# A change to a kernel

A Trainium2 kernel in Tile for eight cores. Each change is traced through the code before it is run; then its result is given, and at the end why.

## The inputs

From the reference program:

~~~python
D_MODEL = 2048
BATCH = 1
SEQ = 256
DEPTH = 1
GRID_W = 64
CTX_LEN = 256
N_MIXERS = 4
ALPHA = (2.0 * DEPTH) ** 0.25
BETA = (8.0 * DEPTH) ** -0.25
Q_BLOCK = 128
ROPE_THETA = 10000.0
LN_EPS = 1e-6
RMS_EPS = 1e-6
N_MOD = 6
HEAD_DIM = 128
GQA_HEADS = D_MODEL // HEAD_DIM
GQA_KV_HEADS = GQA_HEADS // 4
GQA_GROUP = GQA_HEADS // GQA_KV_HEADS
GQA_QKV = (GQA_HEADS + 2 * GQA_KV_HEADS) * HEAD_DIM
DIFF_HEADS = D_MODEL // (2 * HEAD_DIM)
POOL_WINDOWS = (2, 4, 8, 16)
POOL_GROUP = D_MODEL // len(POOL_WINDOWS)
N_GROUPS = 4
EXPERTS_PER_GROUP = 4
N_EXPERTS = N_GROUPS * EXPERTS_PER_GROUP
TOP_K = 2
EXPERT_FF = 3 * D_MODEL // 8
kernel_name = "hybrid_interleaved_diffusion_trunk"
_drawn_inputs = setup_float32
def setup_float32(seed: int = 0) -> dict:
    key = jax.random.key(0)
    ks = iter(jax.random.split(key, 32))
    d, L = D_MODEL, DEPTH
    nA, nB, nC, nD = _n_uses(0), _n_uses(1), _n_uses(2), _n_uses(3)
    def nrm(shape, std):
        return jax.random.normal(next(ks), shape, jnp.float32) * std
    return {
        'x': nrm((BATCH, SEQ, d), 1.0),
        'c': nrm((BATCH, d), 1.0),
        'ctx': nrm((BATCH, CTX_LEN, d), 1.0),
        'c_ctx': nrm((d,), 1.0),
        'mod_w': nrm((L, d, N_MOD * d), 0.5 * d ** -0.5),
        'mod_b': nrm((L, N_MOD * d), 0.02),
        'ln_g': 1.0 + nrm((L, 2, d), 0.05),
        'ln_b': nrm((L, 2, d), 0.02),
        'rt_grp_w': nrm((L, d, N_GROUPS), d ** -0.5),
        'rt_grp_b': nrm((L, N_GROUPS), 0.01),
        'rt_exp_w': nrm((L, d, N_EXPERTS), d ** -0.5),
        'rt_exp_b': nrm((L, N_EXPERTS), 0.01),
        'ex_w_gate': nrm((L, N_EXPERTS, d, EXPERT_FF), d ** -0.5),
        'ex_w_up': nrm((L, N_EXPERTS, d, EXPERT_FF), d ** -0.5),
        'ex_w_down': nrm((L, N_EXPERTS, EXPERT_FF, d), BETA * EXPERT_FF ** -0.5),
        'conv_in_w': nrm((nA, d, 3 * d), d ** -0.5),
        'conv_w': nrm((nA, 3, d), 3 ** -0.5),
        'conv_out_w': nrm((nA, d, d), BETA * d ** -0.5),
        'pool_w': nrm((nB, len(POOL_WINDOWS), POOL_GROUP, POOL_GROUP), BETA * POOL_GROUP ** -0.5),
        'pool_scale': 1.0 + nrm((nB, d), 0.1),
        'gqa_qkv_w': nrm((nC, d, GQA_QKV), d ** -0.5),
        'gqa_qk_norm': 1.0 + nrm((nC, 2, HEAD_DIM), 0.05),
        'gqa_out_w': nrm((nC, GQA_HEADS * HEAD_DIM, d), BETA * d ** -0.5),
        'diff_qkv_w': nrm((nD, d, 3 * d), d ** -0.5),
        'diff_lambda': nrm((nD, 4, HEAD_DIM), 0.1),
        'diff_subln': 1.0 + nrm((nD, 2 * HEAD_DIM), 0.05),
        'diff_out_w': nrm((nD, d, d), BETA * d ** -0.5),
    }
def setup_float32(seed=0):
    import zlib
    import numpy as np
    out = dict(_drawn_inputs(seed))
    spreads = {}
    factors = {'mod_b': 3.306, 'rt_grp_b': 64.0, 'rt_exp_b': 46.954}
    for name, (base, spread) in spreads.items():
        noise = np.random.default_rng([zlib.crc32(name.encode()), seed]).standard_normal(out[name].shape)
        drawn = base * np.exp(spread * noise) if base else spread * noise
        out[name] = __import__('jax').numpy.asarray(drawn.astype(out[name].dtype))
    for name, factor in factors.items():
        out[name] = (out[name] * factor).astype(out[name].dtype)
    return out
def setup_inputs():
    return {k: jnp.asarray(v).astype(jnp.bfloat16) for k, v in setup_float32(0).items()}
~~~

## The kernel

This version passes the check below. Parts that the changes do not touch are left out, as marked.

~~~python
from concourse import bass, mybir
ALPHA = 2.0 ** 0.25
EPS = 1e-6
ACT = mybir.ActivationFunctionType
ALU = mybir.AluOpType
AX = mybir.AxisListType
BF = mybir.dt.bfloat16
F32 = mybir.dt.float32
U32 = mybir.dt.uint32
CORES = ("core_a", "core_b", "hbm")
G = [list(range(8))]
KB = 1024
E = mybir.EngineType
ENG = (E.PE, E.DVE, E.Activation, E.Pool, E.SP)
def input_shard_spec():
    return {
        "c": (None, CORES),
        "mod_w": (None, CORES, None),
        "conv_w": (None, None, CORES),
        "conv_out_w": (None, CORES, None),
        "ex_w_gate": (None, CORES, None, None),
        "ex_w_up": (None, CORES, None, None),
        "ex_w_down": (None, CORES, None, None),
    }
def kernel(tc, ins, outs):
    nc = tc.nc
    out = outs[0]
    with (
        tc.sbuf_pool(name="big", bufs=1) as big,
        tc.sbuf_pool(name="sb", bufs=1) as sb,
        tc.psum_pool(name="ps", bufs=1) as psp,
        tc.manual_schedule(engines=set(ENG)),
    ):
        last = []
        def follow(d, before):
            tc.add_manual_dep(
                d.ins,
                before.ins.name,
                mybir.DependencyInfo(mybir.DependencyClass.Sync, mybir.DependencyReason.DATA),
                reason="pace",
            )
        def load(dst, src, after=()):
            n = dst.shape[1] // 2
            for h in (slice(0, n), slice(n, 2 * n)):
                d = nc.sync.dma_start(out=dst[:, h], in_=src[:, h])
                if len(last) >= 3:
                    follow(d, last[-3])
                for i in after:
                    follow(d, i)
                after = ()
                last.append(d)
        def at(name, shape, dt, kb):
            return big.tile(shape, dt, name=name, offset=int(kb * KB))
        allp_a = sb.tile([128, 8, 32], F32, name="allp_a")
        allp_b = sb.tile([128, 8, 32], F32, name="allp_b")
        allp_d = sb.tile([128, 8, 16], F32, name="allp_d")
        allp_c = sb.tile([128, 8, 16], F32, name="allp_c")
        recvb = sb.tile([128, 8, 16, 32], BF, name="recvb")
        h2a = sb.tile([128, 2, 2048], BF, name="h2a")
        comba = sb.tile([128, 2, 16], F32, name="comba")
        hgy = sb.tile([128, 8, 512], BF, name="hgy")
        send = sb.tile([128, 8, 16, 32], BF, name="send")
        x_sb = at("x_sb", [128, 2, 2048], BF, 0)
        m01 = [at(f"m01_{a}", [128, 4096], BF, 8 + 8 * a) for a in range(2)]
        win = [at(f"win{i}", [128, 16, 256], BF, 24 + 8 * i) for i in range(3)]
        wout = at("wout", [128, 2, 2048], BF, 136)
        rtg = at("rtg", [16, 128, 4], BF, 72)
        rte = at("rte", [16, 128, 16], BF, 73)
        gc = [at(f"gc{h}", [128, 256], F32, 80 + h) for h in range(2)]
        u = [at(f"u{h}", [128, 258], F32, 82 + 1.5 * h) for h in range(2)]
        y = at("y", [128, 2, 256], BF, 85)
        mrest = {i: at(f"m{i}", [128, 2, 2048], BF, kb) for i, kb in ((2, 144), (3, 152), (4, 72), (5, 80))}
        xT = at("xT", [128, 4096], BF, 48)
        hT = at("hT", [128, 4096], BF, 56)
        z1 = at("z1", [128, 16, 32], F32, 64)
        xn1 = at("xn1", [128, 16, 32], F32, 66)
        tmp1 = at("tmp1", [128, 16, 32], F32, 68)
        zz1 = at("zz1", [128, 16, 64], BF, 70)
        xTv = xT[:].rearrange("p (d t) -> p d t", d=16)
        hTv = hT[:].rearrange("p (d t) -> p d t", d=16)
        wg, wu, wd = {}, {}, {}
        for e, base in ((0, 88), (1, 0)):
            for f in range(3):
                wg[e, f] = at(f"wg{e}{f}", [128, 16, 256], BF, base + 16 * f)
                wu[e, f] = at(f"wu{e}{f}", [128, 16, 256], BF, base + 16 * f + 8)
            for q in range(4):
                wd[e, q] = at(f"wd{e}{q}", [128, 6, 512], BF, base + 48 + 6 * q)
        diag_g = at("diag_g", [128, 16, 128], BF, 72)
        Rr = at("Rr", [128, 2048], BF, 76)
        yg0 = at("yg0", [128, 2048], BF, 80)
        yg1 = [at(f"yg1_{i}", [128, 512], BF, 84 + i) for i in range(2)]
        acts = [at(f"act{f}", [128, 128], BF, 86 + 0.25 * f) for f in range(6)]
        rows1 = sb.tile([128, 128], BF, name="rows1")
        rows2 = sb.tile([128, 128], BF, name="rows2")
        nc.vector.memset(rows1[:], 0.0)
        nc.gpsimd.memset(rows2[:], 0.0)
        nc.scalar.dma_start(out=rows1[96:98, :], in_=ins["c"][0, :].rearrange("(a p) -> a p", p=128))
        nc.scalar.dma_start(out=rows1[0:96, :], in_=ins["mod_b"][0, :].rearrange("(a p) -> a p", p=128))
# ... lines 99 to 103 left out
        rtb = sb.tile([1, 20], BF, name="rtb")
# ... lines 105 to 109 left out
        pid_sp = nc.sync.partition_id()
        def load_win(i):
            load(
                win[i][:],
                ins["conv_in_w"][0, :, bass.ds(pid_sp * 256 + i * 2048, 256)].rearrange("(a p) f -> p a f", p=128),
            )
        def load_mod(i):
            load(mrest[i][:], ins["mod_w"][0, :, i * 2048 : (i + 1) * 2048].rearrange("(a p) f -> p a f", p=128))
        def load_g(e, f, after=()):
            load(wg[e, f][:], ins["ex_w_gate"][0, e, :, f * 256 : (f + 1) * 256].rearrange("(a p) f -> p a f", p=128), after)
        def load_u(e, f, after=()):
            load(wu[e, f][:], ins["ex_w_up"][0, e, :, f * 256 : (f + 1) * 256].rearrange("(a p) f -> p a f", p=128), after)
        def load_gu(e, f, after=()):
            load_g(e, f, after)
            load_u(e, f)
        def load_d(e, q):
            load(wd[e, q][:], ins["ex_w_down"][0, e, :, q * 512 : (q + 1) * 512].rearrange("(a p) f -> p a f", p=128))
        load_win(1)
# ... lines 128 to 132 left out
        ident = sb.tile([128, 128], BF, name="ident")
        upper = sb.tile([128, 128], BF, name="upper")
        ones = sb.tile([128, 128], BF, name="ones")
# ... lines 136 to 142 left out
        dmask = sb.tile([128, 32], F32, name="dmask")
        nc.vector.tensor_reduce(out=dmask[:], in_=ident[:].rearrange("p (q t) -> p t q", q=4), axis=AX.X, op=ALU.add)
        mean_w = sb.tile([128, 128], BF, name="mean_w")
        nc.vector.memset(mean_w[:], 1.0 / 2048)
        iota = sb.tile([128, 128], F32, name="iota")
        nc.gpsimd.iota(iota[:], pattern=[[1, 128]], base=0, channel_multiplier=0, allow_small_or_imprecise_dtypes=True)
        epst = sb.tile([128, 1], F32, name="epst")
        nc.gpsimd.memset(epst[:], EPS / ALPHA**2)
        junk = sb.tile([128, 4], F32, name="junk")
        pid_v = nc.vector.partition_id()
        pt = psp.tile([128, 128], BF, name="pt", tag="p0")
        nc.tensor.transpose(pt[:], rows1[:], ident[:])
        cols1 = sb.tile([128, 128], F32, name="cols1")
        nc.vector.tensor_copy(cols1[:], pt[:])
        s_act = sb.tile([128, 2], BF, name="s_act")
        nc.scalar.activation(s_act[:], cols1[:, 96:98], ACT.Silu)
        pt2 = psp.tile([128, 128], BF, name="pt2", tag="p1")
        nc.tensor.transpose(pt2[:], rows2[:], ident[:])
        cols2 = sb.tile([128, 128], F32, name="cols2")
# ... lines 162 to 167 left out
        ) as cc:
            sems = list(cc.sems)
            def gemv(ps, col, lhs):
                for a in range(2):
                    nc.tensor.matmul(ps[:, col : col + 1], lhsT=lhs(a), rhs=s_act[:, a : a + 1], start=(a == 0), stop=(a == 1))
            def scatter(src, dst, d0, d1):
                recv = sems.pop()
                inc = cc.remote_dma_broadcast_einops(
                    dst[:, :, d0:d1, :].rearrange("p r d t -> p r (d t)"),
                    src[:, :, d0:d1, :].rearrange("p r d t -> p r (d t)"),
                    remote_sem=recv,
                    rearrange="R p S f -> S p R f",
                )
                return recv, inc
            def send_mod(ps, n, name, allp):
                part = sb.tile([128, n], F32, name=f"part_{name}")
                nc.vector.tensor_copy(part[:], ps)
                recv = sems.pop()
                inc = cc.remote_dma_broadcast_einops(allp[:], part[:], remote_sem=recv, repeat="R p f -> S p R f")
                return recv, inc
            def recv_mod(h, n, name, bias, allp):
                res = sb.tile([128, n], F32, name=f"mod_{name}")
                cc.wait_inc(*h, acquire=[allp[:]])
                nc.vector.tensor_reduce(out=res[:], in_=allp[:].rearrange("p r f -> p f r"), axis=AX.X, op=ALU.add)
                nc.vector.tensor_tensor(out=res[:], in0=res[:], in1=bias, op=ALU.add)
                return res
            pm = psp.tile([128, 32], F32, name="pm", tag="p2")
# ... lines 195 to 197 left out
            rtw = sb.tile([128, 20, 16], BF, name="rtw")
            prt = psp.tile([128, 20, 16], BF, name="prt", tag="p6")
# ... lines 200 to 205 left out
            for k in range(8):
                px = psp.tile([128, 2, 256], BF, name=f"px{k}", tag=f"p{3 + k % 4}")
# ... lines 208 to 217 left out
            sc1 = sb.tile([128, 16], F32, name="sc1")
# ... lines 219 to 228 left out
            AB = xT[:, 0:1040].rearrange("p (d m) -> p d m", d=16)
# ... lines 230 to 232 left out
            for n, i in enumerate((1, 2, 0)):
                for h in range(2):
                    pc = psp.tile([128, 256], F32, name=f"pc{i}{h}", tag=f"p{2 * n + h}")
# ... lines 236 to 239 left out
                    if n == 1 and h == 0:
                        pm2 = psp.tile([128, 16], F32, name="pm2", tag="p7")
# ... lines 242 to 249 left out
                    elif i == 2:
                        nc.vector.tensor_tensor(out=u[h][:, 1:257], in0=pc[:], in1=gc[h][:], op=ALU.mult)
                        cw = [cols1[:, 98 + 2 * k + h : 99 + 2 * k + h] for k in range(3)]
                        nc.vector.tensor_scalar(gc[h][:], u[h][:, 0:256], cw[0], None, ALU.mult)
                        for k in (1, 2):
# ... lines 255 to 259 left out
            for k in range(8):
                po = psp.tile([128, 2, 256], F32, name=f"po{k}", tag=f"p{k % 7}")
# ... lines 262 to 269 left out
                for j in range(2):
# ... lines 271 to 273 left out
                    else:
                        nc.scalar.activation(dst[:, j], src[:, j], ACT.Copy, scale=m2[:, d : d + 1])
                    if k % 4 == 3 and j:
                        gate = ev
                if k == 3:
                    h_o = [scatter(send, recvb, 0, 8)]
                    pm34 = psp.tile([128, 32], F32, name="pm34", tag="p7")
                    for i in (3, 4):
                        for j in range(16):
                            gemv(pm34, (i - 3) * 16 + j, lambda a: mrest[i][:, a, j * 128 : (j + 1) * 128])
                    hb = send_mod(pm34[:], 32, "b", allp_b)
            h_o.append(scatter(send, recvb, 8, 16))
            load_u(0, 0, (gate,))
            load_gu(0, 1)
            load_mod(5)
            mod34 = recv_mod(hb, 32, "b", cols1[:, 48:80], allp_b)
            m3, m4 = mod34[:, 0:16], mod34[:, 16:32]
            A2 = sb.tile([128, 16], F32, name="A2")
            B2 = sb.tile([128, 16], F32, name="B2")
            nc.vector.scalar_tensor_tensor(out=A2[:], in0=m4, scalar=1.0, in1=g1, op0=ALU.add, op1=ALU.mult)
            nc.vector.scalar_tensor_tensor(out=B2[:], in0=m4, scalar=1.0, in1=b1, op0=ALU.add, op1=ALU.mult)
            nc.vector.tensor_tensor(out=B2[:], in0=B2[:], in1=m3, op=ALU.add)
            diag_a = xT[:, 2048:4096].rearrange("p (d m) -> p d m", d=16)
            R1 = hT[0:65, 2048:4096]
            nc.vector.tensor_copy(AB[:, :, 0], A2[:])
            nc.vector.tensor_copy(AB[:, :, 64], B2[:])
            for q in range(4):
                pR = psp.tile([65, 512], F32, name=f"pR{q}", tag=("p2", "p3", "p4", "p6")[q])
                for j in range(4):
                    nc.tensor.matmul(pR[:, j * 128 : (j + 1) * 128], lhsT=AB[:, 4 * q + j, :], rhs=ident[:], start=True, stop=True)
                if q % 2:
                    nc.vector.tensor_copy(R1[:, q * 512 : (q + 1) * 512], pR[:])
                else:
                    nc.scalar.copy(R1[:, q * 512 : (q + 1) * 512], pR[:])
            lgx = sb.tile([32, 16], F32, name="lgx")
            nc.gpsimd.memset(lgx[:], -3.0e38)
            for d in range(16):
                if d % 2:
                    nc.scalar.activation(diag_a[:, d, :], ident[:], ACT.Copy, scale=A2[:, d : d + 1])
                else:
                    nc.vector.tensor_scalar(diag_a[:, d, :], ident[:], A2[:, d : d + 1], None, ALU.mult)
            wAB = at("wAB", [128, 16, 41], F32, 66)
            ones_f = sb.tile([128, 32], F32, name="ones_f")
            nc.gpsimd.memset(ones_f[:], 1.0)
            nc.gpsimd.memset(wAB[:], 1.0 / 2048)
            rtwv = rtw[:].rearrange("p e d -> p d e")
            nc.gpsimd.tensor_tensor(out=wAB[:, :, 0:20], in0=rtwv, in1=A2[:].unsqueeze(2).broadcast_to([128, 16, 20]), op=ALU.mult)
            nc.gpsimd.tensor_tensor(out=wAB[:, :, 21:41], in0=rtwv, in1=B2[:].unsqueeze(2).broadcast_to([128, 16, 20]), op=ALU.mult)
            nc.scalar.activation(junk[:, 0:1], epst[:], ACT.Sqrt)
            def bc_t(v):
                return v.unsqueeze(2).broadcast_to([128, 16, 32])
            def bc_d(v):
                return v.unsqueeze(1).broadcast_to([128, 16, 32])
            pst = psp.tile([128, 64], F32, name="pst", tag="p1")
            pyt = [psp.tile([128, 256], F32, name=f"pyt{h}", tag=f"p{2 + h}") for h in range(2)]
            plg = psp.tile([32, 21], F32, name="plg", tag="p6")
            pz = [psp.tile([128, 256], F32, name=f"pz1{h}", tag=("p0", "p5")[h]) for h in range(2)]
            for h in range(2):
                sl = slice(8 * h, 8 * h + 8)
                cc.wait_inc(*h_o[h], acquire=[recvb[:, :, sl, :]])
                nc.tensor.matmul(pz[h][:], lhsT=ident[:], rhs=xo[:, sl, :].rearrange("p d t -> p (d t)"), start=True, stop=False)
                for r in range(8):
                    nc.tensor.matmul(
                        pz[h][:], lhsT=ident[:], rhs=recvb[:, r, sl, :].rearrange("p d t -> p (d t)"), start=False, stop=(r == 7)
                    )
                zv = pz[h][:].rearrange("p (d t) -> p d t", t=32)
                nc.scalar.copy(zz1[:, sl, 0:32], zv)
                nc.scalar.activation(zz1[:, sl, 32:64], zv, ACT.Square)
                nc.vector.tensor_copy(z1[:, sl, :], zv)
                if h == 0:
                    psa = psp.tile([32, 41], F32, name="psa", tag="p7")
                    for d in range(16):
                        nc.tensor.matmul(psa[:], lhsT=ones_f[:], rhs=wAB[:, d, :], start=(d == 0), stop=False, skip_group_check=True)
                    nc.tensor.matmul(
                        psa[:, 21:41], lhsT=ones[0:1, 0:32], rhs=rtb[:], start=False, stop=True, skip_group_check=True
                    )
                    sab = sb.tile([32, 41], F32, name="sab")
                    nc.vector.tensor_copy(sab[:], psa[:])
            for h in range(2):
                for d in range(8 * h, 8 * h + 8):
                    nc.tensor.matmul(pst[:], lhsT=mean_w[:], rhs=zz1[:, d, :], start=(d == 0), stop=(d == 15), skip_group_check=True)
                for d in range(8 * h, 8 * h + 8):
                    q, j = d // 4, d % 4
                    nc.tensor.matmul(
                        pyt[j // 2][32 * q : 32 * q + 32, (j % 2) * 128 : (j % 2 + 1) * 128], lhsT=zz1[:, d, 0:32], rhs=diag_a[:, d, :],
                        start=(j % 2 == 0), stop=False, tile_position=(0, 32 * q), skip_group_check=True,
                    )
            mu = sb.tile([128, 32], F32, name="mu")
            var = sb.tile([128, 32], F32, name="var")
            L1 = sb.tile([128, 32], BF, name="L1")
            rs1 = sb.tile([128, 1], F32, name="rs1")
            stdm = sb.tile([128, 32], F32, name="stdm")
# ... lines 366 to 368 left out
            nc.vector.tensor_scalar(var[:], var[:], 0.0, None, ALU.max)
            nc.scalar.activation(var[:], var[:], ACT.Sqrt, bias=epst[:])
            nc.vector.tensor_copy(L1[64:128, :], var[64:128, :])
            for h in range(2):
                for q in range(4):
                    nc.tensor.matmul(
                        pyt[h][32 * q : 32 * q + 32, :], lhsT=L1[0:65, :], rhs=R1[:, q * 512 + h * 256 : q * 512 + h * 256 + 256],
                        start=False, stop=True, tile_position=(0, 32 * q), skip_group_check=True,
                    )
            for d in range(16):
                nc.tensor.matmul(plg[:], lhsT=z1[:, d, :], rhs=wAB[:, d, 0:21], start=(d == 0), stop=(d == 15))
            nc.vector.tensor_tensor(out=stdm[:], in0=var[:], in1=dmask[:], op=ALU.mult)
            nc.vector.tensor_reduce(out=rs1[:], in_=stdm[:], axis=AX.X, op=ALU.add)
            nc.vector.reciprocal(rs1[:], rs1[:])
            h2t = hT[:, 0:512]
            nc.vector.tensor_scalar(h2t[:, 0:256], pyt[0][:], rs1[:], None, ALU.mult)
            nc.scalar.activation(h2t[:, 256:512], pyt[1][:], ACT.Copy, scale=rs1[:])
            nc.scalar.activation(junk[:, 1:2], epst[:], ACT.Silu)
            recv = sems.pop()
            inc = 0
            for q in range(4):
                for t in range(2):
                    inc += cc.remote_dma_broadcast_einops(
                        h2a[:, t, q * 512 : (q + 1) * 512], h2t[32 * q + 16 * t : 32 * q + 16 * t + 16, :], remote_sem=recv,
                        repeat="R p f -> S (R p) f",
                    )
            h_h2a = recv, inc
            pm5 = psp.tile([128, 16], F32, name="pm5", tag="p7")
            for j in range(16):
                gemv(pm5, j, lambda a: mrest[5][:, a, j * 128 : (j + 1) * 128])
            def warm(after, n):
                pw = psp.tile([128, 512], F32, name=f"pw_{after.ins.name}", tag="p7")
                for i in range(n):
                    mm = nc.tensor.matmul(pw[:], lhsT=ident[:], rhs=yg0[:, 0:512], start=True, stop=True)
                    if i == 0:
                        follow(mm, after)
            nc.gpsimd.memset(yg0[:], 0.0)
            pr = sb.tile([32, 20], F32, name="pr")
            nmu = sb.tile([32, 1], F32, name="nmu")
            nc.vector.scalar_tensor_tensor(out=nmu[:], in0=plg[:, 20:21], scalar=-1.0, in1=rs1[0:32, :], op0=ALU.mult, op1=ALU.mult)
            nc.vector.scalar_tensor_tensor(out=pr[:], in0=sab[:, 0:20], scalar=nmu[:], in1=sab[:, 21:41], op0=ALU.mult, op1=ALU.add)
            nc.vector.scalar_tensor_tensor(out=pr[:], in0=plg[:, 0:20], scalar=rs1[0:32, :], in1=pr[:], op0=ALU.mult, op1=ALU.add)
            nc.vector.tensor_copy(lgx[:, 0:4], pr[:, 0:4])
            mx = sb.tile([32, 8], F32, name="mx")
            ix = sb.tile([32, 8], U32, name="ix")
            ixf = sb.tile([32, 8], F32, name="ixf")
# ... lines 415 to 417 left out
            oh = sb.tile([32, 4], F32, name="oh")
            nc.vector.tensor_scalar(oh[:], iota[0:32, 0:4], ixf[:, 0:1], None, ALU.is_equal)
            nmx = sb.tile([32, 1], F32, name="nmx")
            nc.vector.tensor_scalar(nmx[:], mx[:, 0:1], -0.5, None, ALU.mult)
            th = sb.tile([32, 4], F32, name="th")
            nc.scalar.activation(th[:], lgx[:, 0:4], ACT.Tanh, bias=nmx[:], scale=0.5)
            lsel = sb.tile([32, 4, 4], F32, name="lsel")
# ... lines 425 to 428 left out
            mx2 = sb.tile([32, 8], F32, name="mx2")
            ix2 = sb.tile([32, 8], U32, name="ix2")
            ixf2 = sb.tile([32, 8], F32, name="ixf2")
            im = nc.vector.max(out=mx2[:], in_=lgx[:, 8:16])
            warm(im, 5)
            df = sb.tile([32, 1], F32, name="df")
            nc.vector.tensor_tensor(out=df[:], in0=mx2[:, 0:1], in1=mx2[:, 1:2], op=ALU.subtract)
            t2 = sb.tile([32, 1], F32, name="t2")
# ... lines 437 to 439 left out
            den = sb.tile([32, 4], F32, name="den")
            nc.vector.tensor_scalar(den[:], th[:], -1.0, 1.0, ALU.mult, ALU.add)
            nc.vector.reciprocal(den[:], den[:])
            pe = sb.tile([32, 4], F32, name="pe")
            nc.vector.scalar_tensor_tensor(out=pe[:], in0=th[:], scalar=1.0, in1=den[:], op0=ALU.add, op1=ALU.mult)
            pgs = sb.tile([32, 1], F32, name="pgs")
            nc.vector.tensor_reduce(out=pgs[:], in_=pe[:], axis=AX.X, op=ALU.add)
            nc.vector.reciprocal(pgs[:], pgs[:])
            w12 = sb.tile([32, 2], F32, name="w12")
# ... lines 449 to 451 left out
            wsel = sb.tile([32, 4], F32, name="wsel")
            wsel2 = sb.tile([32, 4], F32, name="wsel2")
# ... lines 454 to 456 left out
            comb = sb.tile([32, 4, 4], F32, name="comb")
            gate = nc.vector.tensor_tensor(
                out=comb[:], in0=oh[:].unsqueeze(2).broadcast_to([32, 4, 4]), in1=wsel[:].unsqueeze(1).broadcast_to([32, 4, 4]), op=ALU.mult
            )
            recv = sems.pop()
            inc = 0
            for t in range(2):
                inc += cc.remote_dma_broadcast_einops(
                    comba[:, t, :], comb[16 * t : 16 * t + 16].rearrange("p a b -> p (a b)"), remote_sem=recv, repeat="R p f -> S (R p) f"
                )
            hc = send_mod(pm5[:], 16, "c", allp_c)
            cc.wait_inc(*h_h2a, acquire=[h2a[:]])
            cc.wait_inc(recv, inc, acquire=[comba[:]])
            x2hi = sb.tile([128, 16, 32], BF, name="x2hi")
            x2lo = sb.tile([128, 16, 32], BF, name="x2lo")
            rsr = sb.tile([128, 32], F32, name="rsr")
            nc.vector.reciprocal(rsr[:], var[:])
            nc.vector.tensor_copy(mu[:], pst[:, 0:32])
            nc.gpsimd.tensor_tensor(out=xn1[:], in0=z1[:], in1=bc_d(mu[:]), op=ALU.subtract)
            nc.gpsimd.tensor_tensor(out=xn1[:], in0=xn1[:], in1=bc_d(rsr[:]), op=ALU.mult)
            nc.gpsimd.tensor_tensor(out=tmp1[:], in0=xn1[:], in1=bc_t(g1), op=ALU.mult)
            nc.gpsimd.tensor_tensor(out=tmp1[:], in0=tmp1[:], in1=bc_t(b1), op=ALU.add)
            nc.gpsimd.tensor_copy(x2hi[:], tmp1[:])
            nc.gpsimd.tensor_tensor(out=x2lo[:], in0=tmp1[:], in1=x2hi[:], op=ALU.subtract)
            load_gu(0, 2, (gate,))
            for q in range(4):
# ... lines 483 to 485 left out
            for q in range(4):
                load_d(1, q)
            nc.gpsimd.memset(Rr[:], 0.0)
            for d in range(16):
                nc.gpsimd.tensor_scalar(diag_g[:, d, :], ident[:], g2[:, d : d + 1], None, ALU.mult)
            cwt = sb.tile([128, 2, 2], F32, name="cwt")
            nc.vector.tensor_copy(cwt[:], comba[:, :, bass.ds(pid_v * 2, 2)])
            msk = sb.tile([128, 2, 2], BF, name="msk")
            nc.vector.tensor_scalar(msk[:], cwt[:], 0.0, None, ALU.is_gt)
            ppos = psp.tile([128, 2, 2], F32, name="ppos", tag="p5")
            nc.tensor.matmul(ppos[:, 0, :], lhsT=upper[:], rhs=msk[:, 0, :], start=True, stop=True)
            nc.tensor.matmul(ppos[:, 1, :], lhsT=ones[:], rhs=msk[:, 0, :], start=True, stop=False)
            nc.tensor.matmul(ppos[:, 1, :], lhsT=upper[:], rhs=msk[:, 1, :], start=False, stop=True)
            posm = sb.tile([128, 2, 2], F32, name="posm")
            nc.vector.tensor_scalar(posm[:], cwt[:], 0.0, -10000.0, ALU.is_gt, ALU.mult)
            nc.vector.scalar_tensor_tensor(out=posm[:], in0=posm[:], scalar=10000.0, in1=ppos[:], op0=ALU.add, op1=ALU.add)
            S = sb.tile([128, 2, 2, 128], BF, name="S")
            Sw = h2a[:, 1, 0:512].rearrange("p (t e c) -> p t e c", t=2, e=2)
            SwT = [sb.tile([128, 256], BF, name=f"SwT{e}") for e in range(2)]
            hg = hgy[:].rearrange("p r f -> p (r f)").rearrange("p (e d c) -> p e d c", e=2, d=16)
            def dispatch():
                for t in range(2):
                    for e in range(2):
                        nc.vector.tensor_scalar(S[:, t, e, :], iota[:], posm[:, t, e : e + 1], None, ALU.is_equal)
                for d2 in range(8):
                    pg = psp.tile([128, 2, 2, 128], F32, name=f"pgat{d2}", tag=f"p{d2 % 4}")
                    for j in range(2):
                        d = 2 * d2 + j
                        for t in range(2):
                            nc.tensor.matmul(
                                pg[:, j], lhsT=h2a[:, t, d * 128 : (d + 1) * 128], rhs=S[:, t], start=(t == 0), stop=(t == 1)
                            )
                    dst = hg[:, :, 2 * d2 : 2 * d2 + 2, :].rearrange("p e d c -> p d e c")
                    if d2 % 2:
                        nc.vector.tensor_copy(dst, pg[:])
                    else:
                        nc.scalar.copy(dst, pg[:])
            def weigh(transpose):
                for e in range(2):
                    if transpose:
                        ps = psp.tile([128, 256], BF, name=f"psw{e}", tag=f"p{e}")
                        for t in range(2):
                            nc.tensor.transpose(ps[:, t * 128 : (t + 1) * 128], Sw[:, t, e, :], ident[:])
                        nc.vector.tensor_copy(SwT[e][:], ps[:])
                    else:
                        for t in range(2):
                            nc.vector.tensor_scalar(
                                Sw[:, t, e, :], iota[:], posm[:, t, e : e + 1], cwt[:, t, e : e + 1], ALU.is_equal, ALU.mult
                            )
            def gate_up(e, middle=None):
                for f in range(6):
                    if middle and f in (1, 3):
                        middle(f == 3)
                    pgu = psp.tile([128, 2, 128], F32, name=f"pgu{e}{f}", tag=f"p{4 + f % 2}")
                    for i, w in enumerate((wg, wu)):
                        for k in range(16):
                            nc.tensor.matmul(
                                pgu[:, i, :], lhsT=w[e, f // 2][:, k, (f % 2) * 128 : (f % 2 + 1) * 128], rhs=hg[:, e, k, :],
                                start=(k == 0), stop=(k == 15),
                            )
                    sg = sb.tile([128, 128], F32, name="sg", tag="sg", bufs=2)
                    nc.scalar.activation(sg[:], pgu[:, 0, :], ACT.Silu)
                    nc.vector.tensor_tensor(out=acts[f][:], in0=sg[:], in1=pgu[:, 1, :], op=ALU.mult)
            def down(e, q, dst):
                for h in range(2):
                    pd = psp.tile([128, 256], F32, name=f"pd{e}{q}{h}", tag=f"p{6 + h}")
                    for f in range(6):
                        nc.tensor.matmul(
                            pd[:], lhsT=acts[f][:], rhs=wd[e, q][:, f, h * 256 : (h + 1) * 256], start=(f == 0), stop=(f == 5)
                        )
                    if h:
                        nc.scalar.copy(dst[:, 256:512], pd[:])
                    else:
                        nc.vector.tensor_copy(dst[:, 0:256], pd[:])
            dispatch()
            gate_up(0, weigh)
            for q in range(4):
                down(0, q, yg0[:, q * 512 : (q + 1) * 512])
            mod5 = recv_mod(hc, 16, "c", cols1[:, 80:96], allp_c)
            nc.vector.tensor_scalar(mod5[:], mod5[:], 1.0 / ALPHA, None, ALU.mult)
            nc.scalar.dma_start(out=Rr[0:1, :], in_=ins["ln_g"][0, 1:2, :])
            nc.scalar.dma_start(out=Rr[64:65, :], in_=ins["ln_b"][0, 1:2, :])
            gate_up(1)
            nc.scalar.activation(junk[:, 2:3], acts[5][:, 0:1], ACT.Sqrt, bias=epst[:], scale=0.0)
            zz = h2a[:, 0, 0:1024].rearrange("p (d f) -> p d f", d=16)
            st = psp.tile([128, 2, 32], F32, name="st", tag="p1")
            yps = [psp.tile([128, 256], F32, name=f"yps{h}", tag=f"p{4 * h}") for h in range(2)]
            def combine(q):
                for h in range(2):
                    pc = psp.tile([128, 2, 256], F32, name=f"pcm{q}{h}", tag=f"p{2 + h}")
                    for j in range(2):
                        jj = 2 * h + j
                        d = 4 * q + jj
                        nc.tensor.matmul(pc[:, j, :], lhsT=yg0[:, d * 128 : (d + 1) * 128], rhs=SwT[0][:], start=True, stop=False)
                        nc.tensor.matmul(
                            pc[:, j, :], lhsT=yg1[q % 2][:, jj * 128 : (jj + 1) * 128], rhs=SwT[1][:], start=False, stop=True
                        )
                    for j in range(2):
                        d = 4 * q + 2 * h + j
                        dst = send[:, :, d, :].rearrange("p r (t q) -> p t r q", t=2)
                        src = pc[:, j, :].rearrange("p (t r q) -> p t r q", t=2, q=16)
                        if h:
                            nc.vector.tensor_scalar(dst, src, mod5[:, d : d + 1], None, ALU.mult)
                        else:
                            nc.scalar.activation(dst, src, ACT.Copy, scale=mod5[:, d : d + 1])
                return scatter(send, recvb, 4 * q, 4 * q + 4)
            def reduce_piece(q):
                cc.wait_inc(*hq[q], acquire=[recvb[:, :, 4 * q : 4 * q + 4, :]])
                pzq = psp.tile([128, 128], F32, name=f"pz{q}", tag="p5")
                sl = slice(4 * q, 4 * q + 4)
                for n, part in enumerate((x2hi[:, sl, :], x2lo[:, sl, :])):
                    nc.tensor.matmul(pzq[:], lhsT=ident[:], rhs=part.rearrange("p d t -> p (d t)"), start=(n == 0), stop=False)
                for r in range(8):
                    nc.tensor.matmul(
                        pzq[:], lhsT=ident[:], rhs=recvb[:, r, sl, :].rearrange("p d t -> p (d t)"), start=False, stop=(r == 7)
                    )
                zv = pzq[:].rearrange("p (d t) -> p d t", t=32)
                nc.scalar.copy(zz[:, sl, 0:32], zv)
                nc.scalar.activation(zz[:, sl, 32:64], zv, ACT.Square)
            def stat_piece(q):
                for d in range(4 * q, 4 * q + 4):
                    first, lastd = d == 0, d == 15
                    nc.tensor.matmul(
                        st[:], lhsT=mean_w[:], rhs=zz[:, d, :].rearrange("p (a t) -> p a t", a=2), start=first, stop=lastd,
                        skip_group_check=True,
                    )
                for j in range(4):
                    nc.tensor.matmul(
                        yps[j // 2][32 * q : 32 * q + 32, (j % 2) * 128 : (j % 2 + 1) * 128], lhsT=zz[:, 4 * q + j, 0:32],
                        rhs=diag_g[:, 4 * q + j, :], start=(j % 2 == 0), stop=False, tile_position=(0, 32 * q), skip_group_check=True,
                    )
            hq = {}
            down(1, 0, yg1[0])
            for q in range(4):
                if q < 3:
                    down(1, q + 1, yg1[(q + 1) % 2])
                if q > 1:
                    stat_piece(q - 2)
                hq[q] = combine(q)
                if q:
                    reduce_piece(q - 1)
            stat_piece(2)
            reduce_piece(3)
            stat_piece(3)
            musq = sb.tile([128, 32], F32, name="musq")
            vr = sb.tile([128, 32], F32, name="vr")
            rstd = sb.tile([128, 1], F32, name="rstd")
            L = sb.tile([128, 32], BF, name="L")
            nc.scalar.activation(musq[:], st[:, 0, :], ACT.Square)
            nc.vector.tensor_tensor(out=vr[:], in0=st[:, 1, :], in1=musq[:], op=ALU.subtract)
            nc.vector.tensor_scalar(vr[:], vr[:], 0.0, None, ALU.max)
            nc.scalar.activation(vr[:], vr[:], ACT.Sqrt, bias=epst[:])
            nc.vector.tensor_scalar(L[0:64, :], st[0:64, 0, :], -1.0, None, ALU.mult)
            nc.vector.tensor_copy(L[64:128, :], vr[64:128, :])
# ... lines 640 to 642 left out
            for h in range(2):
                for q in range(4):
                    nc.tensor.matmul(
                        yps[h][32 * q : 32 * q + 32, :], lhsT=L[0:65, :], rhs=Rr[0:65, q * 512 + h * 256 : q * 512 + h * 256 + 256],
                        start=False, stop=True, tile_position=(0, 32 * q), skip_group_check=True,
                    )
            yo = h2a[:, 0, 1024:1536].rearrange("p (h f) -> p h f", h=2)
            ya = hgy[:].rearrange("p r f -> p (r f)").rearrange("p (h r f) -> p h r f", h=2, r=8)
            ov = out[0, :, :].rearrange("(r t) (q h f) -> h q t r f", t=32, q=4, h=2)
            nc.vector.tensor_scalar(yo[:, 0, :], yps[0][:], rstd[:], None, ALU.mult)
            nc.scalar.activation(yo[:, 1, :], yps[1][:], ACT.Copy, scale=rstd[:])
            ho = []
            for h in range(2):
                recv = sems.pop()
                inc = cc.remote_dma_broadcast_einops(ya[:, h], yo[:, h, :], remote_sem=recv, repeat="R p f -> S p R f")
                ho.append((recv, inc))
            for h in range(2):
                cc.wait_inc(*ho[h], acquire=[ya[:, h]])
                for q in range(4):
                    (nc.sync, nc.scalar)[q % 2].dma_start(out=ov[h, q], in_=ya[32 * q : 32 * q + 32, h])
~~~

## The check

Each version is built for the chip and then run in the instruction-level simulator with its race detector on. The run must end, and the outputs must be finite and agree with the reference within bounds. A version can fail by a data race, a semaphore race, a deadlock, NaN or inf, wrong values, a read of memory that it has not written, or a refusal by the build. The simulator fills memory that was never written with NaN and refuses most reads of bytes that still belong to an earlier tile. Tile gives a tile its slot at its first write; tiles of one tag take their slots in the order in which the code first writes them, while other ready work may be reordered; a deadlock over slots is found when the kernel is built.

## Change 1, to the kernel above

~~~diff
--- before.py
+++ after.py
@@ -56,7 +56,8 @@
         allp_d = sb.tile([128, 8, 16], F32, name="allp_d")
         allp_c = sb.tile([128, 8, 16], F32, name="allp_c")
         recvb = sb.tile([128, 8, 16, 32], BF, name="recvb")
-        h2a = sb.tile([128, 2, 2048], BF, name="h2a")
+        h2a = sb.tile([128, 8, 512], BF, name="h2a")
+        h2f = h2a[:].rearrange("p k f -> p (k f)")
         comba = sb.tile([128, 2, 16], F32, name="comba")
         hgy = sb.tile([128, 8, 512], BF, name="hgy")
         send = sb.tile([128, 8, 16, 32], BF, name="send")
@@ -286,6 +287,7 @@
             load_u(0, 0, (gate,))
             load_gu(0, 1)
             load_mod(5)
+            nc.scalar.activation(junk[:, 0:1], epst[:], ACT.Sqrt)
             mod34 = recv_mod(hb, 32, "b", cols1[:, 48:80], allp_b)
             m3, m4 = mod34[:, 0:16], mod34[:, 16:32]
             A2 = sb.tile([128, 16], F32, name="A2")
@@ -308,7 +310,7 @@
             lgx = sb.tile([32, 16], F32, name="lgx")
             nc.gpsimd.memset(lgx[:], -3.0e38)
             for d in range(16):
-                if d % 2:
+                if d % 3 == 2:
                     nc.scalar.activation(diag_a[:, d, :], ident[:], ACT.Copy, scale=A2[:, d : d + 1])
                 else:
                     nc.vector.tensor_scalar(diag_a[:, d, :], ident[:], A2[:, d : d + 1], None, ALU.mult)
@@ -319,7 +321,6 @@
             rtwv = rtw[:].rearrange("p e d -> p d e")
             nc.gpsimd.tensor_tensor(out=wAB[:, :, 0:20], in0=rtwv, in1=A2[:].unsqueeze(2).broadcast_to([128, 16, 20]), op=ALU.mult)
             nc.gpsimd.tensor_tensor(out=wAB[:, :, 21:41], in0=rtwv, in1=B2[:].unsqueeze(2).broadcast_to([128, 16, 20]), op=ALU.mult)
-            nc.scalar.activation(junk[:, 0:1], epst[:], ACT.Sqrt)
             def bc_t(v):
                 return v.unsqueeze(2).broadcast_to([128, 16, 32])
             def bc_d(v):
@@ -340,15 +341,6 @@
                 nc.scalar.copy(zz1[:, sl, 0:32], zv)
                 nc.scalar.activation(zz1[:, sl, 32:64], zv, ACT.Square)
                 nc.vector.tensor_copy(z1[:, sl, :], zv)
-                if h == 0:
-                    psa = psp.tile([32, 41], F32, name="psa", tag="p7")
-                    for d in range(16):
-                        nc.tensor.matmul(psa[:], lhsT=ones_f[:], rhs=wAB[:, d, :], start=(d == 0), stop=False, skip_group_check=True)
-                    nc.tensor.matmul(
-                        psa[:, 21:41], lhsT=ones[0:1, 0:32], rhs=rtb[:], start=False, stop=True, skip_group_check=True
-                    )
-                    sab = sb.tile([32, 41], F32, name="sab")
-                    nc.vector.tensor_copy(sab[:], psa[:])
             for h in range(2):
                 for d in range(8 * h, 8 * h + 8):
                     nc.tensor.matmul(pst[:], lhsT=mean_w[:], rhs=zz1[:, d, :], start=(d == 0), stop=(d == 15), skip_group_check=True)
@@ -377,33 +369,33 @@
                     )
             for d in range(16):
                 nc.tensor.matmul(plg[:], lhsT=z1[:, d, :], rhs=wAB[:, d, 0:21], start=(d == 0), stop=(d == 15))
+            psa = psp.tile([32, 41], F32, name="psa", tag="p7")
+            for d in range(16):
+                nc.tensor.matmul(psa[:], lhsT=ones_f[:], rhs=wAB[:, d, :], start=(d == 0), stop=False, skip_group_check=True)
+            nc.tensor.matmul(
+                psa[:, 21:41], lhsT=ones[0:1, 0:32], rhs=rtb[:], start=False, stop=True, skip_group_check=True
+            )
             nc.vector.tensor_tensor(out=stdm[:], in0=var[:], in1=dmask[:], op=ALU.mult)
             nc.vector.tensor_reduce(out=rs1[:], in_=stdm[:], axis=AX.X, op=ALU.add)
             nc.vector.reciprocal(rs1[:], rs1[:])
-            h2t = hT[:, 0:512]
+            h2t = at("h2t", [128, 512], BF, 1)
             nc.vector.tensor_scalar(h2t[:, 0:256], pyt[0][:], rs1[:], None, ALU.mult)
             nc.scalar.activation(h2t[:, 256:512], pyt[1][:], ACT.Copy, scale=rs1[:])
             nc.scalar.activation(junk[:, 1:2], epst[:], ACT.Silu)
             recv = sems.pop()
             inc = 0
-            for q in range(4):
-                for t in range(2):
-                    inc += cc.remote_dma_broadcast_einops(
-                        h2a[:, t, q * 512 : (q + 1) * 512], h2t[32 * q + 16 * t : 32 * q + 16 * t + 16, :], remote_sem=recv,
-                        repeat="R p f -> S (R p) f",
-                    )
+            h2q = h2t[:].rearrange_multi_partition("(k l) f -> k l f", k=8)
+            inc = cc.remote_dma_broadcast_einops(h2a[:], h2q, remote_sem=recv, repeat="R k l f -> S (R l) k f")
             h_h2a = recv, inc
-            pm5 = psp.tile([128, 16], F32, name="pm5", tag="p7")
-            for j in range(16):
-                gemv(pm5, j, lambda a: mrest[5][:, a, j * 128 : (j + 1) * 128])
             def warm(after, n):
-                pw = psp.tile([128, 512], F32, name=f"pw_{after.ins.name}", tag="p7")
+                pw = psp.tile([128, 512], F32, name=f"pw_{after.ins.name}", tag="p0")
                 for i in range(n):
-                    mm = nc.tensor.matmul(pw[:], lhsT=ident[:], rhs=yg0[:, 0:512], start=True, stop=True)
+                    mm = nc.tensor.matmul(pw[:], lhsT=ident[:], rhs=xT[:, 2048:2560], start=True, stop=True)
                     if i == 0:
                         follow(mm, after)
-            nc.gpsimd.memset(yg0[:], 0.0)
             pr = sb.tile([32, 20], F32, name="pr")
+            sab = sb.tile([32, 41], F32, name="sab")
+            nc.vector.tensor_copy(sab[:], psa[:])
             nmu = sb.tile([32, 1], F32, name="nmu")
             nc.vector.scalar_tensor_tensor(out=nmu[:], in0=plg[:, 20:21], scalar=-1.0, in1=rs1[0:32, :], op0=ALU.mult, op1=ALU.mult)
             nc.vector.scalar_tensor_tensor(out=pr[:], in0=sab[:, 0:20], scalar=nmu[:], in1=sab[:, 21:41], op0=ALU.mult, op1=ALU.add)
@@ -464,7 +456,6 @@
                 inc += cc.remote_dma_broadcast_einops(
                     comba[:, t, :], comb[16 * t : 16 * t + 16].rearrange("p a b -> p (a b)"), remote_sem=recv, repeat="R p f -> S (R p) f"
                 )
-            hc = send_mod(pm5[:], 16, "c", allp_c)
             cc.wait_inc(*h_h2a, acquire=[h2a[:]])
             cc.wait_inc(recv, inc, acquire=[comba[:]])
             x2hi = sb.tile([128, 16, 32], BF, name="x2hi")
@@ -500,7 +491,7 @@
             nc.vector.tensor_scalar(posm[:], cwt[:], 0.0, -10000.0, ALU.is_gt, ALU.mult)
             nc.vector.scalar_tensor_tensor(out=posm[:], in0=posm[:], scalar=10000.0, in1=ppos[:], op0=ALU.add, op1=ALU.add)
             S = sb.tile([128, 2, 2, 128], BF, name="S")
-            Sw = h2a[:, 1, 0:512].rearrange("p (t e c) -> p t e c", t=2, e=2)
+            Sw = h2f[:, 2048:2560].rearrange("p (t e c) -> p t e c", t=2, e=2)
             SwT = [sb.tile([128, 256], BF, name=f"SwT{e}") for e in range(2)]
             hg = hgy[:].rearrange("p r f -> p (r f)").rearrange("p (e d c) -> p e d c", e=2, d=16)
             def dispatch():
@@ -513,7 +504,7 @@
                         d = 2 * d2 + j
                         for t in range(2):
                             nc.tensor.matmul(
-                                pg[:, j], lhsT=h2a[:, t, d * 128 : (d + 1) * 128], rhs=S[:, t], start=(t == 0), stop=(t == 1)
+                                pg[:, j], lhsT=h2a[:, d // 4 * 2 + t, d % 4 * 128 : d % 4 * 128 + 128], rhs=S[:, t], start=(t == 0), stop=(t == 1)
                             )
                     dst = hg[:, :, 2 * d2 : 2 * d2 + 2, :].rearrange("p e d c -> p d e c")
                     if d2 % 2:
@@ -532,6 +523,12 @@
                             nc.vector.tensor_scalar(
                                 Sw[:, t, e, :], iota[:], posm[:, t, e : e + 1], cwt[:, t, e : e + 1], ALU.is_equal, ALU.mult
                             )
+            def mod_c():
+                pm5 = psp.tile([128, 16], F32, name="pm5", tag="p2")
+                for j in range(16):
+                    gemv(pm5, j, lambda a: mrest[5][:, a, j * 128 : (j + 1) * 128])
+                hm["c"] = send_mod(pm5[:], 16, "c", allp_c)
+            hm = {}
             def gate_up(e, middle=None):
                 for f in range(6):
                     if middle and f in (1, 3):
@@ -558,16 +555,17 @@
                     else:
                         nc.vector.tensor_copy(dst[:, 0:256], pd[:])
             dispatch()
+            mod_c()
             gate_up(0, weigh)
             for q in range(4):
                 down(0, q, yg0[:, q * 512 : (q + 1) * 512])
-            mod5 = recv_mod(hc, 16, "c", cols1[:, 80:96], allp_c)
+            mod5 = recv_mod(hm["c"], 16, "c", cols1[:, 80:96], allp_c)
             nc.vector.tensor_scalar(mod5[:], mod5[:], 1.0 / ALPHA, None, ALU.mult)
             nc.scalar.dma_start(out=Rr[0:1, :], in_=ins["ln_g"][0, 1:2, :])
             nc.scalar.dma_start(out=Rr[64:65, :], in_=ins["ln_b"][0, 1:2, :])
             gate_up(1)
             nc.scalar.activation(junk[:, 2:3], acts[5][:, 0:1], ACT.Sqrt, bias=epst[:], scale=0.0)
-            zz = h2a[:, 0, 0:1024].rearrange("p (d f) -> p d f", d=16)
+            zz = h2f[:, 0:1024].rearrange("p (d f) -> p d f", d=16)
             st = psp.tile([128, 2, 32], F32, name="st", tag="p1")
             yps = [psp.tile([128, 256], F32, name=f"yps{h}", tag=f"p{4 * h}") for h in range(2)]
             def combine(q):
@@ -616,14 +614,18 @@
                     )
             hq = {}
             down(1, 0, yg1[0])
-            for q in range(4):
-                if q < 3:
-                    down(1, q + 1, yg1[(q + 1) % 2])
-                if q > 1:
-                    stat_piece(q - 2)
-                hq[q] = combine(q)
-                if q:
-                    reduce_piece(q - 1)
+            down(1, 1, yg1[1])
+            hq[0] = combine(0)
+            down(1, 2, yg1[0])
+            hq[1] = combine(1)
+            reduce_piece(0)
+            down(1, 3, yg1[1])
+            stat_piece(0)
+            hq[2] = combine(2)
+            reduce_piece(1)
+            hq[3] = combine(3)
+            stat_piece(1)
+            reduce_piece(2)
             stat_piece(2)
             reduce_piece(3)
             stat_piece(3)
@@ -646,7 +648,7 @@
                         yps[h][32 * q : 32 * q + 32, :], lhsT=L[0:65, :], rhs=Rr[0:65, q * 512 + h * 256 : q * 512 + h * 256 + 256],
                         start=False, stop=True, tile_position=(0, 32 * q), skip_group_check=True,
                     )
-            yo = h2a[:, 0, 1024:1536].rearrange("p (h f) -> p h f", h=2)
+            yo = h2f[:, 1024:1536].rearrange("p (h f) -> p h f", h=2)
             ya = hgy[:].rearrange("p r f -> p (r f)").rearrange("p (h r f) -> p h r f", h=2, r=8)
             ov = out[0, :, :].rearrange("(r t) (q h f) -> h q t r f", t=32, q=4, h=2)
             nc.vector.tensor_scalar(yo[:, 0, :], yps[0][:], rstd[:], None, ALU.mult)
~~~

### Trace

1. The diff, hunk by hunk.
- `h2a` becomes `[128, 8, 512]`, with flat view `h2f`.
- The `ACT.Sqrt` preload moves before `recv_mod(hb, ...)`.
- `diag_a` is split by `d % 3 == 2` between ScalarE and VectorE.
- `psa` moves from the `pz` loop to after `plg` (tag p7), and `sab` moves down with its copy.
- `h2t` becomes its own tile at 1 KiB of `big`. Eight broadcasts become one, through `rearrange_multi_partition`.
- `pm5` and send "c" leave the early place (p7) for `mod_c()` after `dispatch()` (p2).
- `warm` uses p0 and reads `xT[:, 2048:2560]`. The `yg0` memset goes.
- `Sw`, `zz`, `yo` and the gather index are re-expressed.
- The last loop over `combine`, `down`, `reduce_piece` and `stat_piece` is unrolled in a new order.

2. Does the new `h2a` layout deliver the same data? Formerly `h2a[:, t, q*512 : (q+1)*512]` came from partitions `32q+16t .. +16`. Now `"(k l) f -> k l f"` with k=8 gives partition 16k+l, so k = 2q+t. The destination `S (R l) k f` puts sender R's row l at partition 16R+l, block k. The old `S (R p) f` also put it at partition 16R+p. The gather reads block `d // 4 * 2 + t` and columns `d % 4 * 128`:
- d=0, t=0: block 0, column 0.
- d=6, t=1: block 3, column 256, which is q=1, t=1.
- d=15, t=1: block 7, column 384.

These match the old `d * 128` position in each case.

3. Is the source pattern legal? The Trainium skill's DMA page warns that an SBUF-side pattern whose later dim steps whole partitions is mis-addressed by the DGE. Here l does step partitions. However, the view is made by `rearrange_multi_partition`, not the plain `rearrange`, and is handed to the remote broadcast helper rather than to a raw `dma_start`. The helper's lowering is not printed, so this stays a residual risk. The printed lines show no mismatch of shape: 8·16·512 on the source and `[128, 8, 512]` on the destination, where R=8 times l=16 is 128.

4. Who else owns 1–2 KiB of `big`? `x_sb` covers 0–8 KiB (2·2048·2 bytes) and `wg[1, 0]` covers 0–8 KiB. `x_sb` feeds the transposes at the start (left out), long before `pyt`. The printed loads up to `h2t` are `load_u(0, 0)`, `load_gu(0, 1)` and `load_mod(5)`. The expert-1 gate load is not printed; it can sit only in the three left-out lines after `load_gu(0, 2, (gate,))` or in some other unseen line. In the former place it is traced after the broadcast that reads `h2t`, so the tracked write-after-read holds it. The old `h2t` at 56–57 KiB was likewise overlapped by `wd[1, 1]` (54–60 KiB). The writers are both halves, `[:, 0:256]` from VectorE and `[:, 256:512]` from ScalarE, so all 512 columns are written before the send.

5. Is `mrest[5]` intact when `mod_c` runs so late? It covers 80–88 KiB. Its overlappers are `yg0` (80–84), `yg1` (84–86) and `acts` (86–87.5). The old memset of `yg0` is removed, which is needed now that the gemv comes later. The first `acts` write is in `gate_up(0, weigh)`, traced after `mod_c()`, and `yg0` is first written by `down(0, q)` after that. `diag_g` (72–76) and `Rr` (76–80) end at 80. So the gemv reads the loaded weights.

6. With the memset gone, is `yg0` read unwritten? `warm` no longer reads it. `combine` reads it after `down(0, q)` has written q=0..3, each as two 256-column halves, 2048 columns in all. Closed.

7. What does `warm` read? `xT[:, 2048:2560]` is the `diag_a` region for d=0..3, and all 16 blocks were written, at d%3==2 by ScalarE and otherwise by VectorE. It lies at 52–53 KiB under `wd[1, 0]` (48–54), whose load is traced after `warm(im, 5)`. Other `warm` calls, if any, are in left-out lines.

8. PSUM tags.
- p0: `pz1` half 0 is read by `zz1` and `z1` copies, then come `pw`, `psw0`/`pgat0`, and later `yps0`. `pw` has no reader and ends with its matmuls.
- p7: `pm34` is read by `send_mod`, then `psa` is read by the `sab` copy, then `pd..1`.
- p2: `pyt0` is read into `h2t`, then `pgat2` and `pgat6` are copied out by ScalarE, then `pm5` is copied by `send_mod`, then `pcm`.

Each next tile's first write follows the earlier tile's last read in code order, and no tile waits for a later one.

9. Does the moved `psa` still see `wAB`? `wAB` occupies 66 to about 68.6 KiB, over `xn1` (66–68) and the start of `tmp1`. The Pool writes to `xn1` come after the `cc.wait_inc` on `comba`, hence in code after `psa`. `sab` is copied from `psa` before its first use in `pr`. The matmul flags are the same: start on d=0, then accumulation, then the bias on columns 21:41.

10. Semaphores and hang. `send_mod` still pops one semaphore, and `hm["c"]` is set by `mod_c()` before `recv_mod(hm["c"], ...)`. The total number of pops is unchanged, and every core pops in the same order. The single broadcast returns one `inc`, waited once with `acquire=[h2a[:]]`. Each core sends "c" after `dispatch`, which needs only `h2a` and `comba` from the others, both sent earlier, so no cross-core cycle forms. The moved `Sqrt` reads only `epst`.

11. Views on `h2a`. `Sw` at flat 2048:2560 is block 4, the same bytes as the old `h2a[:, 1, 0:512]`, written in `weigh(False)` after the gathers. `zz` at 0:1024 and `yo` at 1024:1536 keep their bytes also. Sharing stays ordered by tracked reads.

12. The unrolled tail. `yg1[0]` is written by `down(1,0)`, read by `combine(0)`, then rewritten by `down(1,2)`. `yg1[1]` is written by `down(1,1)`, read by `combine(1)`, then rewritten by `down(1,3)`. `combine(2)` and `combine(3)` follow. `reduce_piece(0)` precedes `stat_piece(0)`, `reduce_piece(1)` precedes `stat_piece(1)`, and likewise 2 and 3. `st` starts at d=0 in `stat_piece(0)` and stops at d=15 in `stat_piece(3)`. In `yps`, each quadrant's j=0 and j=2 starts come first in their own bank and quadrant, so bits are cleared once. `pz{q}` on p5 is read into `zz` before the next. `hq[q]` is set before each wait.

13. Weighing. No traced step yields a failure. The riskiest new access is the single broadcast from `h2t` with its partition-splitting view; the index arithmetic of step 2 closes its values, while its lowering is unseen. The next is the late read of `mrest[5]`, closed by `mod_c()` standing before `gate_up(0, weigh)` and by the removed memset. The forecast is a pass.

Verdict before the run: it passes the check (chance of passing: 77 in 100).

### Result

The version passed the check.

## Why change 1 passed

A near version deadlocked:

~~~text
concourse.bass_interp.DeadlockException: Deadlock detected!
Tile act0_163 (needed by I-1100, InstTensorTensor from kernel.py::547) is waiting for a slot of tag 'offset=88064 bytes=256 bufs=1 align_bytes=32' of pool 'big' (bufs=1); live tiles on the bytes of that tag's free slots: m5_131.
Tile pgu02_1141 (needed by I-1142, InstMatmult from kernel.py::541) is waiting for a slot of tag 'p4' of pool 'ps' (bufs=1); all of that tag's slots are held by pgu00_1065.
If the tiles on a line above must be live at the same time, raise bufs= for their tag or give some of them another tag.
[cut]
~~~

From that version to this one:

~~~diff
--- before.py
+++ after.py
@@ -534,6 +534,4 @@
                     if middle and f in (1, 3):
                         middle(f == 3)
-                    if middle and f == 4:
-                        mod_c()
                     pgu = psp.tile([128, 2, 128], F32, name=f"pgu{e}{f}", tag=f"p{4 + f % 2}")
                     for i, w in enumerate((wg, wu)):
@@ -558,4 +556,5 @@
                         nc.vector.tensor_copy(dst[:, 0:256], pd[:])
             dispatch()
+            mod_c()
             gate_up(0, weigh)
             for q in range(4):
~~~

The change could most easily have broken where the late `pm5` gemv reads `mrest[5]`. That tile, `m5`, starts at 80 KiB and is 8 KiB long, so it covers 80–88 KiB. `yg0`, `yg1` and all six `acts` tiles, from 86 KiB up, lie inside it. The change moves the gemv out of its early place, so the last read of `m5` must not stand behind work that waits for the first write to any of those tiles. The line `mod_c()` between `dispatch()` and `gate_up(0, weigh)` keeps this.

The near version called `mod_c()` inside `gate_up` at `f == 4`. There `acts[0]` is first written at f=0. The message says `act0_163` waits for the tag at `offset=88064`, which is 86·1024, and names `m5_131` as the live tile on those bytes. `m5` could be released only by the gemv, which the code writes after f=0 to f=3. The message's second line shows the rest: `pgu02_1141` waits for tag p4, held by `pgu00_1065`, whose last reader is the blocked multiply into `acts[0]`. TensorE's later gemv matmuls likely stand behind that p4 matmul in order, which closes the cycle. The rule comes from the message and the code: a tile gets its bytes only when the tiles living on them are finished. The deadlock was found at build, so nothing reached a chip.

The trace in hindsight. The forecast was right, and step 5 decided it: `mrest[5]` at 80–88 KiB, with `mod_c()` ahead of the first `acts` and `yg0` writes. Removing the memset of `yg0` matters for the same reason.

Step 12 stands: each `reduce_piece(q)` precedes its `stat_piece(q)`, for 2 and 3 as well. Step 8 is false in "`pw`, `psw0`/`pgat0`": `dispatch()` writes `pgat0` and `pgat4` on p0 before `weigh` writes `psw0`. Step 4 is false in its list of printed loads: `load_win(1)` is printed too, though it writes 32–40 KiB and does not touch `h2t`. Step 5's list of overlappers is incomplete: `gc`, `u` and `y` also lie in 80–88 KiB, but they belong to the convolution stage, and every printed use of them stands before `load_mod(5)`.

Step 3 left the lowering of `rearrange_multi_partition` open; the pass settles it for the simulator only. Steps 4 and 7 rested on left-out lines for the expert-1 gate and other `warm` calls; the result shows no fault there.

To carry over. When a read of a fixed-offset tile is moved later, list every tile whose bytes overlap it and check that the read stands, in code order, before the first write to each one that is first written later than that tile, including writes inside the loop it is moved into.
